# A change to a kernel

A Trainium2 kernel in raw Bass. Each change is traced through the code before it is run; then its result is given, and at the end why.

## The inputs

From the reference program:

~~~python
D_MODEL = 1024
BATCH = 1
SEQ = 512
DEPTH = 1
CHUNK = 64
N_MEM = 256
EPS = 1e-6
NEG_INF = -1e30
N_NORMS = 6
BRANCH_DIM = D_MODEL // 2
N_BRANCH = 3
HEAD_DIM = 64
A_Q_HEADS = BRANCH_DIM // HEAD_DIM
A_KV_HEADS = 2
A_GROUP = A_Q_HEADS // A_KV_HEADS
A_Q_DIM = A_Q_HEADS * HEAD_DIM
A_KV_DIM = A_KV_HEADS * HEAD_DIM
WINDOW = 128
WINDOW_CHUNKS = WINDOW // CHUNK
ATT_BLOCK = 128
SGU_CHUNK = 128
SGU_GROUPS = 4
SGU_DIM = BRANCH_DIM
SGU_GROUP_DIM = SGU_DIM // SGU_GROUPS
POOL_WINDOWS = (2, 4, 8, 16)
POOL_GROUPS = 4
POOL_DIM = BRANCH_DIM
POOL_GROUP_DIM = POOL_DIM // POOL_GROUPS
IN_SIZES = (A_Q_DIM, A_KV_DIM, A_KV_DIM, SGU_DIM, SGU_DIM, POOL_DIM, N_BRANCH * D_MODEL)
IN_DIM = A_Q_DIM + 2 * A_KV_DIM + 2 * SGU_DIM + POOL_DIM + N_BRANCH * D_MODEL
MEM_HEADS = 4
MEM_HEAD_DIM = 128
MEM_DIM = MEM_HEADS * MEM_HEAD_DIM
D_FF = 4 * D_MODEL
MLA_HEADS = 8
MLA_Q_RANK = 384
MLA_KV_RANK = 256
MLA_NOPE_DIM = 64
MLA_ROPE_DIM = 32
MLA_V_DIM = 64
FOX_HEADS = 8
def setup_inputs(seed=0):
    out = dict(first_inputs(seed))
    for name, value in second_inputs(seed + 1).items():
        if name != "x":
            out[name + "_2"] = value
    return out
def setup_inputs(seed=0):
    import zlib
    import numpy as np
    out = dict(_drawn_inputs(seed))
    spreads = {}
    factors = {'attn_sinks': 8.0,
     'b_ada_2': 8.0,
     'norm1_g_2': 8.0,
     'mla_qa_g_2': 8.0,
     'mla_kva_g_2': 8.0,
     'w_uq_2': 4.902,
     'mla_q_g_2': 8.0,
     'mla_k_g_2': 8.0,
     'fox_q_g_2': 8.0,
     'fox_k_g_2': 8.0,
     'b_f_2': 4.184,
     'norm2_g_2': 8.0}
    for name, (base, spread) in spreads.items():
        noise = np.random.default_rng([zlib.crc32(name.encode()), seed]).standard_normal(out[name].shape)
        drawn = base * np.exp(spread * noise) if base else spread * noise
        out[name] = __import__('jax').numpy.asarray(drawn.astype(out[name].dtype))
    for name, factor in factors.items():
        out[name] = (out[name] * factor).astype(out[name].dtype)
    return out
~~~

## The kernel

This version passes the check below. Parts that the changes do not touch are left out, as marked.

~~~python
import math
from contextlib import ExitStack
import numpy as np
import concourse.bass as bass
from concourse import mybir
F32 = mybir.dt.float32
U32 = mybir.dt.uint32
I32 = mybir.dt.int32
ALU = mybir.AluOpType
ACT = mybir.ActivationFunctionType
AX_X = mybir.AxisListType.X
P = 128
SEQ = 512
NT = SEQ // P
HALVES = 2
TH = NT // HALVES
W = TH * P
D = 1024
KB = D // P
N_MEM = 256
EPS = 1e-6
FAR = 1e30
FF_BLOCKS = 32
# ... lines 24 to 39 left out
PH = 2
# ... lines 41 to 63 left out
COLS = {}
_at = 0
for _name, _n in (("c", 8), ("g0", 8), ("g1", 8), ("g2", 8), ("g3", 8), ("g4", 8), ("g5", 8),
                  ("g_mem", 8), ("pool_scale", 4), ("qa_g", 3), ("kva_g", 2), ("norm1_g", 8)):
    COLS[_name] = slice(_at, _at + _n)
    _at += _n
N_COLS = _at
ROWS = {}
_at = 0
for _name, _n in (("sinks", 8), ("b_f", 8), ("mla_q_g", QK), ("mla_k_g", QK), ("fox_q_g", 64), ("fox_k_g", 64)):
    ROWS[_name] = slice(_at, _at + _n)
    _at += _n
N_ROWS = _at
CST = {"ident": slice(0, 128), "mask_band": slice(128, 384), "mask_causal": slice(384, 896),
       "inv_freq": slice(896, 912), "iota": slice(912, 944), "tri": slice(944, 1072), "nibble": slice(1072, 1104),
       "place": slice(1104, 1112), "group": slice(1112, 1128)}
N_CST = 1128
STREAM = (("sgu_v", 4), ("pool_c", 4), ("sgu_u", 4), ("v_attn", 1), ("q_attn", 4), ("k_attn", 1),
          ("gate0", 8), ("branch0", 4), ("gate1", 8), ("branch1", 4), ("gate2", 8), ("branch2", 4),
          ("out", 8), ("kv_mem_k", 4), ("kv_mem_v", 4), ("q_mem", 4), ("o_mem", 4), ("up", 32), ("down", 32),
          ("cq_ckv", 5), ("misc", 1), ("fox_v", 4), ("uq", 3), ("ukv", 2), ("fox_q", 4), ("fox_k", 4), ("o2", 8), ("pq", 16))
N_CHUNKS = sum(n for _, n in STREAM)
FIRST_CHUNK = {}
_at = 0
for _name, _n in STREAM:
    FIRST_CHUNK[_name] = _at
    _at += _n
ORDER = [list(range(N_CHUNKS)),
# ... lines 92 to 101 stand in the diff
    for _name, _n in OUTS:
        if _h and _name in ONCE:
            continue
        LIN[_h][_name] = _at
        _at += _n
    LIN[_h]["end"] = _at
# ... lines 108 to 119 stand in the diff
          "norm2", "up", "down", "norm3", "cq", "lat", "fox_qk", "turn", "mla", "fturn", "fox", "o2", "h2", "pq", "end")
MAGIC = 12582912.0
TWO_PI_A = 6.28125
TWO_PI_B = 0.0019350051879882812
TWO_PI_C = 2 * math.pi - TWO_PI_A - TWO_PI_B
class Steps:
    def __init__(self, eng, own):
        self.eng, self.own, self.count = eng, own, {}
    def __call__(self, ins, sem=None):
        sem = self.own if sem is None else sem
# ... lines 130 to 133 left out
class Pace:
    HEAD, BOTH, TAIL, BEHIND = 2.6, 3.6, 1.9, 6.0
    def __init__(self):
        self.mark, self.lin = {}, []
    def at(self, hf, stage, part=0.0):
# ... lines 139 to 141 left out
    def dot(self, n):
        if n >= HALF_ROWS:
            return math.inf
        first = self.mark[0, "pq"] + 12.0
# ... lines 146 to 150 left out
        last = HALF_ROWS - 1 - V_LAG
        return self.dot(V_LAG + min(i, last)) + max(i - last, 0) * self.TAIL + self.BEHIND
class Between:
    def __init__(self, work):
        self.work, self.next = work, next(work)
    def until(self, now):
        while self.next is not None and self.next <= now:
            self.next = next(self.work, None)
    def rest(self):
# ... lines 160 to 165 left out
    for hf in range(HALVES):
# ... lines 167 to 194 left out
def build(nc, T, out):
    plan = attention_plan()
    pace = Pace()
    with ExitStack() as ctx:
# ... lines 199 to 214 left out
        xT = region(X0, KB, W)
        hT = region(H0, KB, W)
        zT = region(Z0, KB, W)
        sqT = region(S0, KB, W)
# ... lines 219 to 237 left out
        kmT = region(F0, 4, N_MEM)
        vm = region(F0 + 1024, 2, 512)
        qmT = region(F0 + 4704, 4, W)
        ymT = region(F0 + 5728, 4, W)
        hid = region(F0, FF_BLOCKS, W)
# ... lines 243 to 262 left out
        mod = region(U0, 6, D)
        memT = region(U0 + 6144, KB, N_MEM)
# ... lines 265 to 274 left out
        gate2 = sb("gate2", [P, D])
        onehot = sb("onehot", [P, 2 * TOPK * TOPK])
        cand = sb("cand", [P, TOPK * TOPK])
        cols = sb("cols", [P, N_COLS])
        rows = sb("rows", [P, N_ROWS])
        cst = sb("cst", [P, N_CST])
        ones = sb("ones", [P, P])
# ... lines 282 to 298 left out
        mod_cols = sm(2 * KB)
# ... lines 300 to 322 left out
        def row_of(hf, s):
            return mod[:, 2 + s, :] if hf == 0 else rows_b[:, s, :]
# ... lines 325 to 328 left out
        kmT_d = nc.dram_tensor("kmT_d", (P, 4, N_MEM), F32).ap()
        vm_d = nc.dram_tensor("vm_d", (P, 2, 512), F32).ap()
        rows_d = nc.dram_tensor("rows_d", (1, 3 * D), F32).ap()
        x2_d = nc.dram_tensor("x2_d", (P, TH, D), F32).ap()
        psum_all = ctx.enter_context(nc.psum_tensor("bank", [P, 8 * 512], F32))
        psum = [psum_all[:, i * 512:(i + 1) * 512] for i in range(8)]
        turn_bank, y_bank = psum[4], psum[6:8]
        o_bank, pt_bank, s_bank = psum[0], (psum[1], psum[2]), (psum[3], psum[5])
        rbc = psum[5][:, 0:W]
        names = ("consts_in cols_in rows_in x_in mem_in sgu_in sgu_back cnt_in ada_b_in pos_in sub_in rows_back gn2_in mem_back mla_back fox_back "
# ... lines 339 to 345 stand in the diff
                 "u_used gl_ready w_ready idx_turned idxT_ready w_turned wide_ready v_used y_freed y_ready stored "
                 "act_own dve_own").split()
        S = {n: sem(n) for n in names}
        w_landed = [sem(f"w_landed{i}") for i in range(RING)]
        ada_landed = [sem(f"ada_landed{i}") for i in range(ADA_RING)]
        u_landed = [sem(f"u_landed{i}") for i in range(U_BUFS)]
        v_landed = [sem(f"v_landed{i}") for i in range(V_BUFS)]
        block = ctx.enter_context(nc.Block())
        @block.sync
        def _(sp):
            w = T["w_stream"]
            done = [0]
            def weights(hf, first, last):
                for c in ORDER[hf]:
                    if first <= c < last:
# ... lines 361 to 365 left out
            sp.dma_start(cols[:, :], T["cols"]).then_inc(S["cols_in"], 16)
            o2, pq = FIRST_CHUNK["o2"], FIRST_CHUNK["pq"]
            for hf in range(HALVES):
                if hf == 0:
                    weights(0, 0, o2 + RING - 1)
                else:
                    weights(1, 0, 4)
                    sp.wait_ge(S["lin_evacuated"], LIN[0]["end"])
                    sp.dma_start(region(Z0, 1024), T["sgu_rows"].to_broadcast([P, 1024])).then_inc(S["sgu_back"], 16)
# ... lines 375 to 377 left out
                    sp.wait_ge(S["lin_evacuated"], LIN[1]["out"])
                    sp.wait_ge(S["mem_saved"], 32)
                    sp.dma_start(kmT, kmT_d).then_inc(S["mem_back"], 16)
                    sp.dma_start(vm, vm_d).then_inc(S["mem_back"], 16)
                    weights(1, FIRST_CHUNK["out"] + RING + 1, FIRST_CHUNK["fox_v"])
                    sp.wait_ge(S["lin_evacuated"], LIN[1]["down"] + KB)
# ... lines 384 to 398 left out
                else:
                    sp.wait_ge(S["rows_saved"], 16)
                    sp.dma_start(region(F0 + 2048, 3 * D), rows_d.to_broadcast([P, 3 * D])).then_inc(S["rows_back"], 16)
                sp.dma_start(sub_keys, T["sub_keys"]).then_inc(S["sub_in"], 16)
                if hf == 0:
                    sp.wait_ge(S["lin_evacuated"], LIN[0]["o2"])
                    sp.dma_start(xT, T["xT"][1]).then_inc(S["x_in"], 16)
# ... lines 406 to 419 left out
        def _(gp):
            gp.memset(ones[:, :], 1.0).then_inc(S["ones_ready"], 1)
            gp.memset(eps[:, :], EPS).then_inc(S["ones_ready"], 1)
            gp.memset(w_wide[:, :], 0.0).then_inc(S["wide_zero"], 1)
            gp.memset(region(U0, 6 * D), 0.0).then_inc(S["acc_zero"], 1)
            gp.dma_start(memT, T["memT"]).then_inc(S["mem_in"], 16)
            gp.dma_start(region(Z0, 1024), T["sgu_rows"].to_broadcast([P, 1024])).then_inc(S["sgu_in"], 16)
            gp.dma_start(w_pool, T["w_pool"]).then_inc(S["sgu_in"], 16)
            gp.dma_start(w_spT, T["w_spT"]).then_inc(S["sgu_in"], 16)
            gp.dma_start(inv_cnt[:, :, :].rearrange("p a b -> p (a b)"), T["inv_cnt"].to_broadcast([P, 4 * POOL_PAD])).then_inc(S["cnt_in"], 16)
            gp.dma_start(rows[:, :], T["rows"].to_broadcast([P, N_ROWS])).then_inc(S["rows_in"], 16)
            gp.dma_start(pos_i[:, :], T["positions"]).then_inc(S["pos_in"], 16)
            gp.wait_ge(S["acc_zero"], 1)
            gp.dma_start(mod[0:1, :, :].rearrange("p a b -> p (a b)"), T["b_ada"]).then_inc(S["ada_b_in"], 16)
            for p in range(48):
                if p >= ADA_RING:
                    gp.wait_ge(S["ada_used"], p - ADA_RING + 1)
                k, s = p // 6, p % 6
                gp.dma_start(ada_ring[:, p % ADA_RING, :], T["w_ada"][k * P:(k + 1) * P, s * D:(s + 1) * D]).then_inc(ada_landed[p % ADA_RING], 16)
            gp.wait_ge(S["lin_evacuated"], LIN[0]["cq"])
            gp.dma_start(mod[:, 0, :], T["norm2_g"].to_broadcast([P, D])).then_inc(S["gn2_in"], 16)
            gp.wait_ge(S["gain2_ready"], 1)
            gp.dma_start(rows_d, mod[0:1, 2:5, :].rearrange("p a b -> p (a b)")).then_inc(S["rows_saved"], 16)
# ... lines 443 to 480 left out
        def _(pe):
# ... lines 482 to 484 left out
            clock = [0.0]
            experts_now = [None]
            mm = pe.matmul
            EARLY, LATE, FIRST = 4.0, 5.0, 4.0
            def tick(us):
                clock[0] += us
                if experts_now[0] is not None:
                    experts_now[0].until(clock[0] - LATE)
            def fill():
                if experts_now[0] is not None:
                    experts_now[0].until(clock[0] + EARLY)
# ... lines 496 to 506 left out
            def bank():
                n = lin[0] - 3
                if n > 0:
                    pe.wait_ge(S["lin_evacuated"], n)
                lin[0] += 1
                return psum[(lin[0] - 1) % 4]
            def results(ins, n=1):
                ins.then_inc(S["lin_ready"], n)
                pace.lin += [clock[0]] * n
            def linear_fm(src, n_chunks, kb=KB, first_wait=None):
                for c in range(n_chunks):
                    w = take()
                    for m in range(KB // kb):
                        b = bank()
                        for k in range(kb):
                            if first_wait is not None and c == 0 and m == 0:
                                first_wait(k)
                            last = mmw(b[:, 0:W], w[:, (m * kb + k) * P:(m * kb + k + 1) * P], src[:, k, :],
                                       start=k == 0, stop=k == kb - 1)
                        results(last)
                    release[0] += 1
                    tick(3.55)
            def tok_chunks(banks, src, c0, c1, n_chunks, width, kb=KB, first_wait=None):
                for c in range(c0, c1):
                    w = take()
                    for kk in range(kb // n_chunks):
                        k = c * (kb // n_chunks) + kk
                        if first_wait is not None:
                            first_wait(k)
                        for t in range(TH):
                            last = mmw(banks[t][:, 0:width], src[:, k, t * P:(t + 1) * P], w[:, kk * width:(kk + 1) * width],
                                       start=k == 0, stop=k == kb - 1)
                    release[0] += 1
                    tick(3.55)
                return last
            def linear_tok(src, n_chunks, width, kb=KB, first_wait=None):
                banks = [bank() for _ in range(TH)]
                results(tok_chunks(banks, src, 0, n_chunks, n_chunks, width, kb, first_wait), TH)
            norms = [0]
# ... lines 546 to 582 stand in the diff
            def attend(hf, kind, each, q_of, k_of, v_of):
                units, dv, ends = plan[hf, kind]["units"], plan[hf, kind]["dv"], plan[hf, kind]["ends"]
                n = len(units)
                pe.wait_ge(S["lin_evacuated"], lin[0])
                def turned_room(r):
                    if r >= 2:
                        pe.wait_ge(S["pt_copied"], r - 1)
                for i in range(n + 6):
                    if i < n:
# ... lines 592 to 596 left out
                        mm(s_bank[u % 2][:, 0:nk], q_of(x), k_of(x, b0 * P, nk), start=True, stop=True).then_inc(S["s_ready"], 1)
                        if i == 1:
                            fill()
# ... lines 600 to 676 left out
            def dense(hf):
# ... lines 678 to 681 left out
                if hf == 0:
# ... lines 683 to 685 left out
                    tok_chunks(banks, x0T, 0, 2, 4, 512, first_wait=x0_block)
                    pe.wait_ge(S["ones_ready"], 2)
                    sums(KB, b=b_sums)
                    results(tok_chunks(banks, x0T, 2, 4, 4, 512, first_wait=x0_block), TH)
# ... lines 690 to 692 left out
                    linear_fm(hT, 4, first_wait=h_block)
                else:
                    linear_tok(hT, 4, 512, first_wait=h_block)
# ... lines 696 to 704 left out
                pe.wait_ge(S["q_zero"], hf + 1)
                if hf:
                    pe.wait_ge(S["prev_ready"], 1)
# ... lines 708 to 714 left out
                for g in range(4):
                    b = bank()
                    for t in range(TH):
                        last = mm(b[:, t * P:(t + 1) * P], vS[:, t, g * P:(g + 1) * P], w_spT[:, g, :], start=True, stop=True)
                    results(last)
                pe.wait_ge(S["pooled_ready"], 4 * (hf + 1))
                for g in range(4):
                    b = bank()
                    results(mm(b[:, 0:W], w_pool[:, g, :], cT[:, g, POOL_PAD:], start=True, stop=True))
                tick(4.0)
                for n, y in enumerate((yaT, uT, ycT)):
                    mark(f"branch{n}")
                    linear_fm(hT, 8)
                    if n == 1:
                        pe.wait_ge(S["yb_ready"], 4 * (hf + 1))
                    if n == 2:
                        pe.wait_ge(S["lin_evacuated"], LIN[hf]["pooled"] + 4)
                    linear_fm(y, 4, kb=4)
                mark("out")
# ... lines 734 to 750 stand in the diff
                       lambda x: qmT[:, x["h"], x["tl"] * P:(x["tl"] + 1) * P],
                       lambda x, k0, nk: kmT[:, x["h"], 0:nk],
                       lambda x, b: vm[:, b, x["h"] * P:(x["h"] + 1) * P])
# ... lines 754 to 779 stand in the diff
                for m in range(KB):
                    b = bank()
                    for q in range(4):
                        w = take()
                        for k in range(KB):
                            last = mmw(b[:, 0:W], w[:, k * P:(k + 1) * P], hid[:, q * KB + k, :],
                                       start=q == 0 and k == 0, stop=q == 3 and k == KB - 1)
                        release[0] += 1
# ... lines 788 to 795 stand in the diff
                sums(3)
                sums(2, first=3)
                banks = [bank() for _ in range(TH)]
                tok_chunks(banks, hT, 0, 2, 4, 512)
                spread()
                results(tok_chunks(banks, hT, 2, 4, 4, 512), TH)
                spread()
                h_seen[0] += KB
                mark("lat")
                def linear_latent(first, nb, width):
                    ws = []
                    for half in range(2):
                        banks = [bank() for _ in range(TH)]
                        for k in range(nb):
                            if half == 0:
                                ws.append(take())
                            for t in range(TH):
                                last = mmw(banks[t][:, 0:width], cqT[:, first + k, t * P:(t + 1) * P],
                                           ws[k][:, half * width:(half + 1) * width], start=k == 0, stop=k == nb - 1)
                        results(last, TH)
                    release[0] += nb
                    tick(nb * 3.3)
                pe.wait_ge(S["cqn_ready"], 5 * hf + 3)
                linear_latent(0, 3, 384)
                pe.wait_ge(S["cqn_ready"], 5 * hf + 5)
# ... lines 821 to 900 left out
                pe.wait_ge(S["lin_evacuated"], LIN[hf]["pq"])
                pe.wait_ge(S["sub_in"], 16 * (hf + 1))
                def key_scores(h):
                    pe.wait_ge(S["lin_evacuated"], LIN[hf]["pq"] + ((2, 6)[h] if h < 2 else 4 * h))
# ... lines 905 to 924 left out
        def _(ac):
# ... lines 926 to 932 left out
            def evac(dst, func=ACT.Copy, width=512, rows_=P, src=None, **kw):
                b = ready()
                s = b[0:rows_, 0:width] if src is None else src(b)
                ac.activation(dst, s, func, **kw).then_inc(S["lin_evacuated"], 1)
            def squares(src_of, nb, wait=None, sq=sqT):
                for k in range(nb):
                    if wait is not None:
                        wait(k)
                    ac.activation(sq[:, k, :], src_of(k), ACT.Square).then_inc(S["sq_ready"], 1)
            norms = [0]
            def norm_std(width, std=std):
                norms[0] += 1
                b = ready(between=False)
                if norms[0] > 1:
                    ac.wait_ge(S["diag_ready"], norms[0] - 1)
                ac.activation(std, b[:, 0:TH], ACT.Sqrt, scale=1.0 / width, bias=eps[:, 0:1]).then_inc(S["lin_evacuated"], 1)
            def attend(hf, kind, dst):
                units, ends = plan[hf, kind]["units"], plan[hf, kind]["ends"]
                n = len(units)
                for i in range(n + 6):
                    until(hf, kind, i / (n + 6))
                    if i < n:
# ... lines 955 to 960 left out
                        ac.activation(probs[:, u % 3, 0:nk], s_bank[u % 2][:, 0:nk], ACT.Exp, scale=-1.0,
                                      bias=neg_m[:, pr, x["h"]:x["h"] + 1],
# ... lines 963 to 966 left out
                    if 2 <= i <= n + 1:
# ... lines 968 to 973 left out
                        ac.activation(probsT[:, u % 2, 0:nk], pt_bank[x["r"] % 2][:, 0:nk], ACT.Copy).then_inc(S["pt_copied"], 1)
                    if i in ends:
                        x = ends[i]
                        ac.wait_ge(S["pt_ready"], x["ro"] + 1)
                        ac.activation(dst[:, 0:4, x["tl"] * P:(x["tl"] + 1) * P],
                                      pt_bank[x["ro"] % 2][:, :].rearrange("p (a b) -> p a b", a=4), ACT.Copy).then_inc(S["pt_copied"], 1)
# ... lines 980 to 986 left out
            def widen(h):
# ... lines 988 to 995 left out
                ac.activation(w_wide[:, lo:lo + PER_HEAD * step].rearrange("p (i w) -> p i w", i=PER_HEAD)[:, :, 0:P]
                              .rearrange("p i (s c) -> p i s c", s=N_CG)[:, :, :, 0:GT],
                              turn_bank[:, at_:at_ + P].rearrange("p (s i a) -> p i s a", s=N_CG, i=PER_HEAD),
                              ACT.Copy).then_inc(S["wide_ready"], 1)
# ... lines 1000 to 1010 left out
            experts_now = Between(experts())
            def until(hf, stage, part=0.0):
                if hf:
                    experts_now.until(pace.at(hf, stage, part))
            def dense(hf):
                if hf == 0:
                    ac.dma_start(xT, T["xT"][0]).then_inc(S["x_in"], 16)
# ... lines 1018 to 1023 left out
                    ac.activation(silu_c, cols[:, COLS["c"]], ACT.Sigmoid).then_inc(S["sig_c"], 1)
# ... lines 1025 to 1042 left out
                ac.activation(std, rstd, ACT.Sqrt, scale=1.0 / 512, bias=eps[:, 0:1]).then_inc(S["vstd_ready"], 1)
                for t in range(TH):
                    evac(v1[:, 1 + t, :], width=P)
                until(hf, "qkv", 0.2)
                for j in range(4):
                    b = ready()
                    ac.activation(q1T[0:64, j, :], b[0:64, 0:W], ACT.Copy, scale=-0.125)
                    ac.activation(q1T[64:128, 4 + j, :], b[64:128, 0:W], ACT.Copy, scale=-0.125).then_inc(S["lin_evacuated"], 1)
                evac(k1T[:, P:], width=W)
                until(hf, "band")
                attend(hf, "band", yaT)
                for g in range(4):
                    evac(spT[:, g, :], width=W)
                for g in range(4):
                    evac(ycT[:, g, :], width=W, scale=cols[:, COLS["pool_scale"]][:, g:g + 1])
                for n in range(3):
                    if n == 0:
                        ac.wait_ge(S["yb_ready"], 4 * (hf + 1))
                    else:
                        ac.wait_ge(S["merged_ready"], 3 * KB * hf + KB * n)
                    for k in range(KB):
                        until(hf, f"branch{n}", k / 12)
                        evac(gates[:, k, :], ACT.Sigmoid, width=W)
# ... lines 1066 to 1087 stand in the diff
                    ac.wait_ge(S["lin_evacuated"], lin[0])
                    ac.dma_start(kmT_d, kmT).then_inc(S["mem_saved"], 16)
# ... lines 1090 to 1121 stand in the diff
                    b = ready()
                    ac.activation(sqT[:, k, :], b[:, 0:W], ACT.Square).then_inc(S["sq_ready"], 1)
                    ac.activation(cqT[:, k, :], b[:, 0:W], ACT.Copy).then_inc(S["lin_evacuated"], 1)
                for t in range(TH):
                    evac(misc_tok[:, t, :], width=40)
                norm_std(384)
                norm_std(256)
                until(hf, "cq", 0.7)
                for t in range(TH):
                    evac(v_fox[:, t, :])
                ac.wait_ge(S["fl_arg"], hf + 1)
                ac.activation(fl_b, fl_b, ACT.Exp, scale=-1.0).then_inc(S["fl_exp"], 1)
                ac.wait_ge(S["fl_exp"], 2 * hf + 1)
                ac.activation(fl_b, fl_b, ACT.Ln, bias=ones[:, 0:1]).then_inc(S["fl_exp"], 1)
# ... lines 1136 to 1139 left out
                def tok_squares(n, src, width):
                    if n >= 1:
                        ac.wait_ge(S["tok_ss"], 4 * hf + n)
                    ac.wait_ge(S["lin_evacuated"], lin[0])
                    ac.activation(sq_tok[:, 0:TH * HEADS * width].rearrange("p (a d) -> p a d", d=width), src, ACT.Square)\
                      .then_inc(S["tok_std"], 1)
                def tok_std(n, width):
                    ac.wait_ge(S["tok_ss"], 4 * hf + n + 1)
                    ac.activation(r_tok, ss_tok, ACT.Sqrt, scale=1.0 / width, bias=eps[:, 0:1]).then_inc(S["tok_std"], 1)
# ... lines 1149 to 1182 left out
                if hf == 0:
                    ac.wait_ge(S["lin_evacuated"], lin[0])
# ... lines 1185 to 1193 left out
                if hf == 0:
                    ac.wait_ge(S["lin_evacuated"], lin[0])
# ... lines 1196 to 1208 left out
                for t in range(TH):
# ... lines 1210 to 1213 left out
                    ac.activation(o2_tok[:, t, :], x_tok[:, t, :], ACT.Square, accum_out=std[:, t:t + 1]).then_inc(S["h2_sq"], 1)
                    ac.wait_ge(S["h2_sq"], g + 1)
                    ac.activation(rstd[:, t:t + 1], std[:, t:t + 1], ACT.Sqrt, scale=1.0 / D, bias=eps[:, 0:1]).then_inc(S["h2_std"], 1)
# ... lines 1217 to 1233 left out
                assert lin[0] == LIN[hf]["end"]
            for hf in range(HALVES):
                dense(hf)
            ac.wait_ge(S["lin_evacuated"], LIN[1]["end"])
            for t in range(TH):
                for half in range(2):
                    ac.activation(psum[2 * t + half][:, :], h2_b[:, t, half * 512:(half + 1) * 512], ACT.Copy).then_inc(S["h2_copied"], 1)
            experts_now.rest()
        @block.vector
        def _(ve):
            st = Steps(ve, S["dve_own"])
            norms = [0]
            def evacuated(n):
                experts_now.until(pace.lin[n - 1])
                ve.wait_ge(S["lin_evacuated"], n)
            def spread(sums_out, std=std, rstd=rstd):
                norms[0] += 1
                ve.wait_ge(S["lin_evacuated"], sums_out + 1)
                st(ve.reciprocal(rstd, std))
                st(ve.tensor_tensor(diag[:, :, :], ident.unsqueeze(1).to_broadcast([P, TH, P]),
                                    rstd.unsqueeze(2).to_broadcast([P, TH, P]), ALU.mult), S["diag_ready"])
                ve.wait_ge(S["rbc_ready"], norms[0])
# ... lines 1256 to 1272 stand in the diff
                    ada(ada_done[0])
                    ada_done[0] += 1
            def ada(a):
                s = a % 6
                if a == 0:
                    ve.wait_ge(S["ada_b_in"], 16)
                if s == 0:
                    st(ve.tensor_copy(c_now, silu_c[:, a // 6:a // 6 + 1]))
                ve.wait_ge(ada_landed[a % ADA_RING], 16 * (a // ADA_RING + 1))
                st(ve.scalar_tensor_tensor(mod[:, s, :], ada_ring[:, a % ADA_RING, :], c_now[:, 0:1], mod[:, s, :],
                                           ALU.mult, ALU.add), S["ada_used"])
            def attend(hf, kind):
# ... lines 1285 to 1288 left out
                for i in range(n + 5):
                    until(hf, kind, i / (n + 6))
                    if i < n:
# ... lines 1292 to 1298 left out
                        if kind == "band":
                            st(ve.tensor_tensor_reduce(out=s[:, 0:nk], in0=s[:, 0:nk], in1=cst[:, CST["mask_band"]][:, 256 - nk:256],
                                                       scale=1.0, scalar=3.0e38, op0=ALU.add, op1=ALU.min, accum_out=mx[:, pr, h:h + 1]))
# ... lines 1302 to 1328 left out
            def route(n):
# ... lines 1330 to 1333 left out
                ve.wait_ge(S["lin_evacuated"], LIN[hf]["pq"] + ks_out(h, t % TH) + 1)
# ... lines 1335 to 1387 left out
            def weigh(k):
                ve.wait_ge(S["gate_exp"], k + 1)
                g3 = gate_w[:, k % 2, :].rearrange("p (h s) -> p h s", h=PH)
# ... lines 1391 to 1447 left out
            experts_now = Between(experts())
            BEHIND = dict.fromkeys(("band", "mem", "lat", "fox_qk", "turn", "mla", "fturn", "fox"), 10.0)
            def until(hf, stage, part=0.0):
                if hf:
                    experts_now.until(pace.at(hf, stage, part) - BEHIND.get(stage, 0.0))
            def dense(hf):
# ... lines 1454 to 1468 left out
                else:
                    ve.wait_ge(S["lin_evacuated"], LIN[0]["end"])
# ... lines 1471 to 1473 left out
                    st(ve.tensor_copy(v1[:, 0, :], v_prev[:, :]), S["prev_ready"])
# ... lines 1475 to 1483 left out
                for t in range(TH):
                    evacuated(lin["sgu_v"] + t + 1)
                    sq = region(S0 + 2048 + 512 * t, 512)
# ... lines 1487 to 1526 left out
                for g in range(4):
                    evacuated(lin["sp"] + g + 1)
                    sp = spT[:, g, :].rearrange("p (t i) -> p t i", t=TH)
                    st(ve.tensor_tensor(sp, sp, b_sp_row[:, g, :].unsqueeze(1).to_broadcast([P, TH, P]), ALU.add))
                    st(ve.tensor_tensor(uT[:, g, :], uT[:, g, :], spT[:, g, :], ALU.mult), S["yb_ready"])
                for n in range(3):
# ... lines 1533 to 1535 left out
                    for k in range(KB):
                        until(hf, f"branch{n}", (8 + k / 2) / 12)
                        evacuated(lin[f"branch{n}"] + k + 1)
                        if n == 0:
                            st(ve.tensor_tensor(merged[:, k, :], gates[:, k, :], sqT[:, k, :], ALU.mult), S["merged_ready"])
                        else:
                            st(ve.tensor_tensor(sqT[:, k, :], gates[:, k, :], sqT[:, k, :], ALU.mult))
# ... lines 1543 to 1579 stand in the diff
                    a3 = ang.rearrange("p (t n) -> p t n", t=NT)
                    st(ve.tensor_tensor(a3, pos_f.unsqueeze(2).to_broadcast([P, NT, ROPE_HALF]),
                                        cst[:, CST["inv_freq"]].unsqueeze(1).to_broadcast([P, NT, ROPE_HALF]), ALU.mult))
                    st(ve.tensor_scalar(turns, ang, 1.0 / (2 * math.pi), MAGIC, ALU.mult, ALU.add))
                    st(ve.tensor_scalar(turns, turns, -MAGIC, None, ALU.add))
                    for part in (TWO_PI_A, TWO_PI_B, TWO_PI_C):
                        st(ve.scalar_tensor_tensor(ang, turns, -part, ang, ALU.mult, ALU.add))
                    lim = 3.1415925
                    st(ve.tensor_scalar(sin_t, ang, lim, -lim, ALU.min, ALU.max))
                    st(ve.tensor_scalar(cos_t, ang, math.pi / 2, None, ALU.add))
                    st(ve.tensor_scalar(turns, cos_t, math.pi, -2 * math.pi, ALU.is_gt, ALU.mult))
                    st(ve.tensor_tensor(cos_t, cos_t, turns, ALU.add))
# ... lines 1592 to 1595 left out
                spread(lin["ss_latent"])
                for k in range(3):
                    st(ve.scalar_tensor_tensor(cqT[:, k, :], cqT[:, k, :], cols[:, COLS["qa_g"]][:, k:k + 1], rbc,
                                               ALU.mult, ALU.mult), S["cqn_ready"])
                spread(lin["ss_latent"] + 1)
                for k in range(2):
                    st(ve.scalar_tensor_tensor(cqT[:, 3 + k, :], cqT[:, 3 + k, :], cols[:, COLS["kva_g"]][:, k:k + 1], rbc,
# ... lines 1603 to 1623 left out
                def rotate(src):
                    x1, x2 = src[:, :, :, 64:80], src[:, :, :, 80:96]
# ... lines 1626 to 1705 left out
def lay_out(i):
# ... lines 1707 to 1732 left out
    cols = np.concatenate([col(g("c_2")[0])] + [col(gn[k]) for k in range(6)] +
# ... lines 1734 to 1771 left out
~~~

## The check

Each version is built for the chip and then run in the instruction-level simulator with its race detector on. The run must end, and the outputs must be finite and agree with the reference within bounds. A version can fail by a data race, a semaphore race, a deadlock, NaN or inf, wrong values, a read of memory that it has not written, or a refusal by the build. The simulator fills memory that was never written with NaN and refuses most reads of bytes that still belong to an earlier tile.

## Change 1, to the kernel above

~~~diff
--- before.py
+++ after.py
@@ -92,10 +92,12 @@
          [c for c in range(N_CHUNKS) if not FIRST_CHUNK["kv_mem_k"] <= c < FIRST_CHUNK["q_mem"]]]
 OUTS = (("ss0", 1), ("sgu_v", 2), ("ss_mem", 1), ("pool_c", 4), ("sgu_u", 4), ("v_attn", 2), ("q_attn", 4), ("k_attn", 1), ("sp", 4), ("pooled", 4),
         ("gate0", 8), ("branch0", 8), ("gate1", 8), ("branch1", 8), ("gate2", 8), ("branch2", 8), ("out", 8), ("ss1", 1),
-        ("kv_mem_k", 4), ("ss2", 1), ("kv_mem_v", 2), ("q_mem", 4), ("o_mem", 8), ("ss3", 1), ("mod_cols", 1), ("ss4", 1), ("mod_rows", 8), ("up", 32), ("down", 8), ("ss5", 1), ("ss6", 1),
+        ("kv_mem_k", 4), ("kv_mem_v", 2), ("q_first", 2), ("ss2", 1), ("q_mem", 2), ("o_mem", 8), ("ss3", 1), ("mod2", 2), ("mod3", 2), ("mod4", 2),
+        ("up_first", 2), ("ss4", 1), ("up", 30), ("down", 8), ("ss5", 1), ("mod_cols", 1), ("mod5", 2), ("ss6", 1),
         ("cq", 5), ("misc", 2), ("ss_latent", 2), ("fox_v", 2), ("uq", 4), ("ukv", 4), ("fox_q", 2), ("fox_k", 2), ("fcum", 1),
         ("kT", 4), ("qT", 4), ("fkT", 4), ("fqT", 4), ("x_tok", 4), ("o2", 4), ("ss_next", 1), ("h2T", 4), ("pq", 32))
-ONCE = ("ss0", "ss_mem", "kv_mem_k", "kv_mem_v", "mod_cols", "mod_rows", "ss_next")
+ONCE = ("ss0", "ss_mem", "kv_mem_k", "kv_mem_v", "mod_cols", "mod2", "mod3", "mod4", "mod5", "ss_next")
+FIRST_OUTS = 2
 LIN = [{}, {}]
 _at = 0
 for _h in range(HALVES):
@@ -108,12 +110,14 @@
 SQUARES = [{}, {}]
 _at = 0
 for _h in range(HALVES):
-    for _name, _n in (("x0", 8), ("mem", 8), ("z1", 8), ("x1", 8), ("z2", 8), ("x2", 8), ("z3", 8), ("x3", 8), ("latent", 5), ("next", 8)):
+    for _name, _n in (("x0", 8), ("mem", 8), ("z1", 8), ("x1", 4), ("z2", 8), ("x2", 4), ("z3", 8), ("x3", 4), ("latent", 5), ("next", 8)):
         if _h and _name in ("x0", "mem", "next"):
             continue
         SQUARES[_h][_name] = _at
         _at += _n
-ADDED = {key: n + 1 for n, key in enumerate(((0, "z1"), (0, "z2"), (0, "z3")))}
+ADDED = {(h, name): 5 * h + n + 1 for h in range(HALVES) for n, name in enumerate(("z1", "x1", "z2", "x2", "z3"))}
+def out_at(lin, first, rest, k):
+    return lin[first] + k if k < FIRST_OUTS else lin[rest] + k - FIRST_OUTS
 def ks_out(h, t):
     return (2 if h == 0 else 4 * h + 4 if h < HEADS - 1 else 4 * h + 2) + t
 STAGES = ("norm0", "sgu", "qkv", "band", "sp", "branch0", "branch1", "branch2", "out", "norm1", "q_mem", "mem", "o_mem",
@@ -339,7 +343,7 @@
                  "vfox_back x2_back mem_saved kv_saved mla_saved rows_saved x2_saved "
                  "w_used x0_ready lin_ready lin_evacuated sq_ready sq_added diag_ready rbc_ready h_ready mem_ready "
                  "ones_ready acc_zero sig_c x_ready silu_ready v_sq_ready vstd_ready vs_ready wsp_ready yb_ready pooled_ready "
-                 "q_zero prev_ready merged_ready hid_ready ada_used cqn_ready "
+                 "q_zero prev_ready merged_ready qm_ready hid_scaled hid_ready mod_ready ada_used cqn_ready "
                  "s_ready neg_ready p_ready pt_ready pt_copied av_done o_normed sink_arg sink_exp "
                  "fl_arg fl_exp fl_ready ext_ready trig_arg trig_ready gain2_ready tok_sq tok_ss tok_std tok_ready "
                  "h2_sq h2_std h2_ready h2_copied x2_ready routed e_ready gate_arg gate_exp wide_zero "
@@ -546,37 +550,40 @@
             sq_seen = [0]
             def sums_of_added(hf, name):
                 b = bank()
-                for k in (0, KB - 1):
-                    pe.wait_ge(S["sq_ready"], SQUARES[hf][name] + KB)
-                    if k == 0:
-                        pe.wait_ge(S["sq_added"], ADDED[hf, name])
+                n, other = (KB, KB - 1) if name[0] == "z" else (KB // 2, 1)
+                pe.wait_ge(S["sq_ready"], SQUARES[hf][name] + n)
+                pe.wait_ge(S["sq_added"], ADDED[hf, name])
+                for k in (0, other):
                     for t in range(TH):
                         last = mm(b[:, t:t + 1], sqT[:, k, t * P:(t + 1) * P], ones[:, 0:1],
-                                  start=k == 0 and t == 0, stop=k == KB - 1, skip_group_check=True)
-                sq_seen[0] += KB
+                                  start=k == 0 and t == 0, stop=k == other, skip_group_check=True)
+                sq_seen[0] += n
                 results(last)
-            def sums(nb, first=0, sq=sqT, b=None):
+            def sums(nb, first=0, sq=sqT, b=None, each=1):
                 b = bank() if b is None else b
                 for k in range(nb):
-                    sq_seen[0] += 1
+                    if k % each == 0:
+                        sq_seen[0] += 1
                     pe.wait_ge(S["sq_ready"], sq_seen[0])
                     for t in range(TH):
                         last = mm(b[:, t:t + 1], sq[:, first + k, t * P:(t + 1) * P], ones[:, 0:1],
                                   start=k == 0 and t == 0, stop=k == nb - 1, skip_group_check=True)
                 results(last)
-            def spread():
+            def spread(may_fill=False):
                 norms[0] += 1
-                fill()
+                if may_fill:
+                    fill()
                 pe.wait_ge(S["diag_ready"], norms[0])
                 mm(rbc, ones[:, :], diag[:, :, :], start=True, stop=True).then_inc(S["rbc_ready"], 1)
-            def norm(added=None):
-                if added in ADDED:
-                    sums_of_added(*added)
-                else:
-                    sums(KB)
-                spread()
-                clock[0] += 8.0
+            def norm(hf, name):
+                sums_of_added(hf, name)
+                spread(True)
+                clock[0] += 6.0
                 fill()
+            def mod_row(s):
+                for half in range(2):
+                    b = bank()
+                    results(mm(b[:, :], ones[:, :], mod[:, s, half * 512:(half + 1) * 512], start=True, stop=True))
             h_seen = [0]
             def h_block(k):
                 pe.wait_ge(S["h_ready"], h_seen[0] + k + 1)
@@ -734,17 +741,24 @@
                 pe.wait_ge(S["merged_ready"], 3 * KB * (hf + 1))
                 linear_fm(merged, 8)
                 mark("norm1")
-                norm((hf, "z1"))
-                if hf == 0:
+                if hf == 0:
+                    sums_of_added(hf, "z1")
                     pe.wait_ge(S["mem_ready"], KB)
-                    linear_fm(memT, 4)
-                norm()
-                if hf == 0:
+                    linear_fm(memT, 1)
+                    spread()
+                    linear_fm(memT, 3)
                     linear_tok(memT, 4, 512)
+                else:
+                    norm(hf, "z1")
                 mark("q_mem")
-                linear_fm(hT, 4, first_wait=h_block)
+                linear_fm(hT, FIRST_OUTS, first_wait=h_block)
+                sums_of_added(hf, "x1")
+                linear_fm(hT, 1)
+                spread()
+                linear_fm(hT, 1)
                 h_seen[0] += KB
                 mark("mem")
+                pe.wait_ge(S["qm_ready"], 4 * (hf + 1))
                 if hf:
                     pe.wait_ge(S["mem_back"], 32)
                 attend(hf, "mem", 2.2,
@@ -754,26 +768,21 @@
                 mark("o_mem")
                 linear_fm(ymT, 4, kb=4)
                 mark("norm2")
-                norm((hf, "z2"))
-                if hf == 0:
+                if hf == 0:
+                    sums_of_added(hf, "z2")
                     pe.wait_ge(S["ada_used"], 48)
-                    b = bank()
-                    for j in range(2 * KB):
-                        last = mm(b[:, j:j + 1], mod[:, 0:2, :].rearrange("p a b -> p (a b)")[:, j * P:(j + 1) * P], ones[:, 0:1],
-                                  start=True, stop=True)
-                    results(last)
-                    sums(KB)
-                    for s in range(2, 6):
-                        if s == 4:
-                            spread()
-                        for half in range(2):
-                            b = bank()
-                            results(mm(b[:, :], ones[:, :], mod[:, s, half * 512:(half + 1) * 512], start=True, stop=True))
-                    tick(8.0)
+                    mod_row(2)
+                    spread()
+                    mod_row(3)
+                    mod_row(4)
                 else:
-                    norm()
+                    norm(hf, "z2")
                 mark("up")
-                linear_fm(hT, 32, first_wait=h_block)
+                linear_fm(hT, FIRST_OUTS, first_wait=h_block)
+                sums_of_added(hf, "x2")
+                linear_fm(hT, 1)
+                spread()
+                linear_fm(hT, 32 - FIRST_OUTS - 1)
                 h_seen[0] += KB
                 mark("down")
                 pe.wait_ge(S["hid_ready"], FF_BLOCKS * (hf + 1))
@@ -788,8 +797,18 @@
                         tick(3.55)
                     results(last)
                 mark("norm3")
-                norm((hf, "z3"))
-                norm()
+                norm(hf, "z3")
+                if hf == 0:
+                    b = bank()
+                    for j in range(2 * KB):
+                        last = mm(b[:, j:j + 1], mod[:, 0:2, :].rearrange("p a b -> p (a b)")[:, j * P:(j + 1) * P], ones[:, 0:1],
+                                  start=True, stop=True)
+                    results(last)
+                    mod_row(5)
+                sums(KB, each=2)
+                spread(True)
+                clock[0] += 6.0
+                fill()
                 mark("cq")
                 linear_fm(hT, 5, first_wait=h_block)
                 linear_tok(hT, 1, 40)
@@ -1066,22 +1085,30 @@
                     for k in range(KB):
                         until(hf, f"branch{n}", (8 + k / 2) / 12)
                         evac(sqT[:, k, :], width=W)
-                def z_evac(k):
+                def z_evac(k, gain):
                     b = ready()
                     ac.activation(sqT[:, k, :], b[:, 0:W], ACT.Square).then_inc(S["sq_ready"], 1)
-                    ac.activation(zT[:, k, :], b[:, 0:W], ACT.Copy).then_inc(S["lin_evacuated"], 1)
-                def residual_squares(k):
-                    squares(lambda b: xT[:, b, :], KB, wait=lambda b: ac.wait_ge(S["x_ready"], KB * (3 * hf + k) + b + 1))
+                    ac.activation(zT[:, k, :], b[:, 0:W], ACT.Copy, scale=cols[:, COLS[gain]][:, k:k + 1]).then_inc(S["lin_evacuated"], 1)
+                def residual_pair(n, j, gain=None):
+                    ac.wait_ge(S["x_ready"], KB // 2 * (3 * hf + n) + j + 1)
+                    if gain is not None:
+                        for k in (2 * j, 2 * j + 1):
+                            ac.activation(hT[:, k, :], xT[:, k, :], ACT.Copy, scale=cols[:, COLS[gain]][:, k:k + 1]).then_inc(S["h_ready"], 1)
+                    ac.activation(sqT[:, 2 * j:2 * j + 2, :], xT[:, 2 * j:2 * j + 2, :], ACT.Square).then_inc(S["sq_ready"], 1)
+                def mod_row(s):
+                    for half in range(2):
+                        evac((gate2[:, half * 512:(half + 1) * 512] if s == 5 else mod[:, s, half * 512:(half + 1) * 512]))
                 ac.wait_ge(S["merged_ready"], 3 * KB * (hf + 1))
                 for k in range(KB):
                     until(hf, "out", k / KB)
-                    z_evac(k)
+                    z_evac(k, "g1")
                 norm_std(D)
                 if hf == 0:
-                    for j in range(4):
-                        evac(kmT[:, j, :], width=N_MEM)
-                residual_squares(0)
-                norm_std(D)
+                    evac(kmT[:, 0, :], width=N_MEM)
+                for j in range(KB // 2):
+                    residual_pair(0, j, "g2")
+                    if hf == 0 and j < 3:
+                        evac(kmT[:, j + 1, :], width=N_MEM)
                 if hf == 0:
                     for j in range(2):
                         evac(vm[:, j, :])
@@ -1090,32 +1117,50 @@
                     ac.dma_start(vm_d, vm).then_inc(S["mem_saved"], 16)
                 until(hf, "q_mem")
                 for j in range(4):
+                    if j == FIRST_OUTS:
+                        norm_std(D)
                     evac(qmT[:, j, :], width=W, scale=-1.0 / math.sqrt(128))
                 attend(hf, "mem", ymT)
                 for k in range(KB):
                     until(hf, "o_mem", k / KB)
-                    z_evac(k)
+                    z_evac(k, "g3")
                 until(hf, "norm2")
                 norm_std(D)
                 if hf == 0:
-                    evac(mod_cols, width=2 * KB)
-                residual_squares(1)
-                norm_std(D)
-                if hf == 0:
-                    for s in range(2, 6):
-                        for half in range(2):
-                            evac((gate2[:, half * 512:(half + 1) * 512] if s == 5 else mod[:, s, half * 512:(half + 1) * 512]))
+                    mod_row(2)
+                for j in range(KB // 2):
+                    residual_pair(1, j, "g4")
+                    if hf == 0 and j in (0, 2):
+                        mod_row(3 + j // 2)
                 if hf == 0:
                     ac.wait_ge(S["mem_saved"], 32)
+                def square_hid(k):
+                    ac.wait_ge(S["hid_scaled"], FF_BLOCKS * hf + k + 1)
+                    ac.activation(hid[:, k, :], hid[:, k, :], ACT.Square).then_inc(S["hid_ready"], 1)
+                behind = 5
                 for k in range(FF_BLOCKS):
                     until(hf, "up", k / FF_BLOCKS)
+                    if k == FIRST_OUTS:
+                        norm_std(D)
                     evac(hid[:, k, :], ACT.Relu, width=W)
+                    if k >= behind:
+                        square_hid(k - behind)
+                for k in range(FF_BLOCKS - behind, FF_BLOCKS):
+                    square_hid(k)
                 for k in range(KB):
                     until(hf, "down", k / KB)
-                    z_evac(k)
+                    z_evac(k, "g5")
                 norm_std(D)
-                residual_squares(2)
+                for j in range(KB // 2):
+                    residual_pair(2, j)
+                    if hf == 0 and j == 2:
+                        evac(mod_cols, width=2 * KB)
+                if hf == 0:
+                    mod_row(5)
                 norm_std(D)
+                for k in range(KB):
+                    ac.wait_ge(S["mod_ready"], KB * hf + k + 1)
+                    ac.activation(hT[:, k, :], hT[:, k, :], ACT.Identity, bias=mod_cols[:, k:k + 1]).then_inc(S["h_ready"], 1)
                 until(hf, "cq")
                 for k in range(5):
                     until(hf, "cq", k / 10)
@@ -1256,17 +1301,26 @@
             def scale_blocks(dst, src, gain, nb, sem_):
                 for k in range(nb):
                     st(ve.scalar_tensor_tensor(dst[:, k, :], src[:, k, :], gain[:, k:k + 1], rbc, ALU.mult, ALU.mult), sem_)
-            def add_squares(hf, name):
+            def add_squares(hf, name, of):
                 for k in range(KB - 1):
+                    experts_now.until(pace.lin[LIN[hf][of] + k])
                     ve.wait_ge(S["sq_ready"], SQUARES[hf][name] + k + 1)
                     if k:
                         st(ve.tensor_tensor(sqT[:, 0, :], sqT[:, 0, :], sqT[:, k, :], ALU.add),
                            S["sq_added"] if k == KB - 2 else None)
-            def residual(gain, sums_out):
+            def add_pairs(hf, name):
+                for j in range(KB // 2):
+                    ve.wait_ge(S["sq_ready"], SQUARES[hf][name] + j + 1)
+                    if j:
+                        st(ve.tensor_tensor(sqT[:, 0:2, :], sqT[:, 0:2, :], sqT[:, 2 * j:2 * j + 2, :], ALU.add),
+                           S["sq_added"] if j == KB // 2 - 1 else None)
+            def residual(sums_out):
                 spread(sums_out)
-                for k in range(KB):
-                    st(ve.scalar_tensor_tensor(zT[:, k, :], zT[:, k, :], gain[:, k:k + 1], rbc, ALU.mult, ALU.mult))
-                    st(ve.tensor_tensor(xT[:, k, :], xT[:, k, :], zT[:, k, :], ALU.add), S["x_ready"])
+                r = rbc.unsqueeze(1).to_broadcast([P, 2, W])
+                for j in range(KB // 2):
+                    k2 = slice(2 * j, 2 * j + 2)
+                    st(ve.tensor_tensor(zT[:, k2, :], zT[:, k2, :], r, ALU.mult))
+                    st(ve.tensor_tensor(xT[:, k2, :], xT[:, k2, :], zT[:, k2, :], ALU.add), S["x_ready"])
             ada_done = [0]
             def ada_to(n):
                 while ada_done[0] < n:
@@ -1543,37 +1597,37 @@
                             st(ve.tensor_tensor(merged[:, k, :], merged[:, k, :], sqT[:, k, :], ALU.add), S["merged_ready"])
                 if hf == 0:
                     ada_to(42)
-                if (hf, "z1") in ADDED:
-                    add_squares(hf, "z1")
+                add_squares(hf, "z1", "out")
                 until(hf, "out", 0.95)
-                residual(cols[:, COLS["g1"]], lin["ss1"])
+                residual(lin["ss1"])
+                add_pairs(hf, "x1")
+                evacuated(lin["ss2"] + 1)
                 spread(lin["ss2"])
-                scale_blocks(hT, xT, cols[:, COLS["g2"]], KB, S["h_ready"])
+                for j in range(4):
+                    evacuated(out_at(lin, "q_first", "q_mem", j) + 1)
+                    st(ve.tensor_tensor(qmT[:, j, :], qmT[:, j, :], rbc, ALU.mult), S["qm_ready"])
                 if hf == 0:
                     ada_to(48)
                 until(hf, "mem")
                 attend(hf, "mem")
-                if (hf, "z2") in ADDED:
-                    add_squares(hf, "z2")
+                add_squares(hf, "z2", "o_mem")
                 until(hf, "norm2")
-                residual(cols[:, COLS["g3"]], lin["ss3"])
+                residual(lin["ss3"])
+                add_pairs(hf, "x2")
+                evacuated(lin["ss4"] + 1)
                 spread(lin["ss4"])
-                scale_blocks(hT, xT, cols[:, COLS["g4"]], KB, S["h_ready"])
                 for k in range(FF_BLOCKS):
                     until(hf, "up", (k + 1) / FF_BLOCKS)
-                    evacuated(lin["up"] + k + 1)
-                    st(ve.tensor_tensor(hid[:, k, :], hid[:, k, :], hid[:, k, :], ALU.mult), S["hid_ready"])
-                if (hf, "z3") in ADDED:
-                    add_squares(hf, "z3")
+                    evacuated(out_at(lin, "up_first", "up", k) + 1)
+                    st(ve.tensor_tensor(hid[:, k, :], hid[:, k, :], rbc, ALU.mult), S["hid_scaled"])
+                add_squares(hf, "z3", "down")
                 until(hf, "norm3")
-                residual(cols[:, COLS["g5"]], lin["ss5"])
+                residual(lin["ss5"])
                 if hf == 0:
                     evacuated(lin["mod_cols"] + 1)
                     st(ve.scalar_tensor_tensor(mod_cols[:, KB:], mod_cols[:, KB:], 1.0, cols[:, COLS["norm1_g"]], ALU.add, ALU.mult))
                 spread(lin["ss6"])
-                for k in range(KB):
-                    st(ve.scalar_tensor_tensor(hT[:, k, :], xT[:, k, :], mod_cols[:, KB + k:KB + k + 1], rbc, ALU.mult, ALU.mult))
-                    st(ve.tensor_scalar(hT[:, k, :], hT[:, k, :], mod_cols[:, k:k + 1], None, ALU.add), S["h_ready"])
+                scale_blocks(hT, xT, mod_cols[:, KB:], KB, S["mod_ready"])
                 if hf == 0:
                     ve.wait_ge(S["pos_in"], 16)
                     st(ve.tensor_copy(pos_f, pos_i[:, :]))
~~~

### Trace

1. The diff, in order.
- `OUTS`/`ONCE`/`LIN`: bank outputs reordered, with `q_first` and `up_first` split off and the mod rows moved.
- `SQUARES`/`ADDED`: x groups take 4 increments; five sums per half.
- Semaphores `qm_ready`, `hid_scaled`, `mod_ready` added.
- PE: `sums_of_added`, `sums(each=)`, `spread`, `norm`, `mod_row`; the order in norm1, q_mem, norm2, up and norm3. Touches sqT, psum[0..3], and rbc in psum[5].
- ACT: gain folded into `z_evac`, `residual_pair` writes hT and sqT, squares of hid, bias add into hT.
- DVE: `add_squares`, `add_pairs`, paired `residual`, late multiplication by rbc of qmT and hid.

2. Do the three output orders agree? PE in half 0 after `out`: ss1; kv_mem_k 1, then 3; kv_mem_v 2; q 2; ss2; q 2; o_mem 8; ss3; mod2, mod3, mod4 at 2 each; up 2; ss4; up 1+29; down 8; ss5; mod_cols; mod5 2; ss6. `OUTS` lists the same. ACT: `norm_std`, kmT 0, kmT 1..3 after pairs 0..2, vm, q 0 and 1, `norm_std`, q 2 and 3. Then o_mem, `norm_std`, `mod_row(2)`, row 3 after pair 0, row 4 after pair 2, hid 0 and 1, `norm_std`, hid 2..31, down, `norm_std`, mod_cols after pair 2, `mod_row(5)`, `norm_std`. All match. Half 1 drops exactly the `ONCE` names. `out_at` maps k=0,1 to the first group, k=2 to rest+0, and k=31 to up+29, the last of 30.

3. Do the square counts match? ACT raises `sq_ready` by 8 for z and by 4 for x. PE adds n=8 for z and 4 for x; norm3's `sums(KB, each=2)` raises `sq_seen` at k=0,2,4,6, so 4. `SQUARES` has the same totals. `sq_added` rises once per group: at k=6 in `add_squares`, and at j=3 in `add_pairs`. The order z1,x1,z2,x2,z3 gives 1..5, then 6..10, equal to `5*h+n+1`.

4. Are all eight squares summed? For z, block 0 accumulates 1..6, and PE uses 0 and 7. For x, blocks 0:2 accumulate 2:4, 4:6 and 6:8, and PE uses `(0, 1)`. Both are complete. `start` falls at k=0,t=0 and `stop` at k=other; by the Trainium skill's PSUM page, later columns with clear bits overwrite, so t=1 starts clean.

5. Can ACT overwrite sqT during a sum? `residual_pair` waits on x_ready, which DVE raises after `spread`, after the evacuated z sum. The next `z_evac` follows the x sum's `norm_std` on ACT, whose wait covers the PE reads and DVE adds.

6. hT is now written by ACT earlier. Are old PE readers finished? For g2, ACT has evacuated `out`, issued after every gate matmul. For g4, it has evacuated o_mem, after q_mem. `h_ready` gets 8 from `residual_pair` for q and 8 for up, and 8 from the Identity loop. PE's `h_block` adds k+1 to `h_seen`, which advances by 8 each use. The x3 pairs pass no gain, so they add none. At norm3 DVE's `scale_blocks` into hT follows evacuated ss6, hence follows the up matmuls.

7. Could rbc be overwritten while in use? `spread` on PE waits `diag_ready`, which DVE raises after its earlier rbc reads. Memory attention uses psum[5] as `s_bank[1]`; PE first does `pe.wait_ge(S["qm_ready"], 4 * (hf + 1))`, so the four qmT multiplies are complete. During up nothing else on PE uses psum[5], and down waits for 32 `hid_ready`, each behind its rbc multiply. This suspicion, the sharpest one, closes.

8. Does ACT hang in up? At k=5 it evacuates block 5, then waits for `hid_scaled` 1. DVE needs ss4's std (ACT k=2) and rbc. PE issues up 0,1, ss4, block 2, then `spread`; block 2 needs only three-back evacuations. The chain runs without block 5. At k=31 ACT squares block 26, and the tail does 27..31.

9. Norm1 in half 0: index a is ss1, a+1 is kmT 0, then `spread`. ACT evacuates a and a+1 and waits for x_ready 1, which DVE can raise after PE's `spread`. PE's a+5 bank needs evacuation of a+1 in the four-bank ring, already given. q_first needs 8 `h_ready`, reached after pair 3, whose preceding evac a+4 PE issues without help. Norm2: `spread` comes after mod2, before ACT's pair 0; mod3 and mod4 wait only for earlier banks.

10. Are mod rows still intact at norm3? mod[:,0:2] and mod[:,5] are now read after down. The printed overwrite, `gp.dma_start(mod[:, 0, :]...)`, waits for `LIN[0]["cq"]`, which lies after mod_cols. hid lives from F0. Other tenants of U0 are in omitted lines. `mod_row` evacuates half 0 into columns that the second matmul does not read, after its own `lin_ready`.

11. mod_cols on ACT: written by evac, read as bias. DVE waits for mod_cols evacuated, then raises `mod_ready`, on which ACT waits. The read is ordered, and in half 1 too.

12. Mathematics. Gain folded before the rbc multiply commutes. q scales per token, and rbc is positive, so relu(y)·r squared equals the old value. The modulation is x·(1+s)·g·r plus shift, as before. `residual` takes z and one PSUM operand broadcast to [P,2,W], within the rule of one PSUM input for VectorE. `Copy` with a per-partition scale already serves ycT; Identity with a [P,1] bias fits the ACTIVATE form.

13. x_ready counts: DVE raises 4 per residual, and the waits use `KB // 2 * (3 * hf + n) + j + 1`; the last is 24. Any other x_ready user would be in omitted lines.

14. Expert interleaving: `add_squares` calls `experts_now.until` at PE times, as `evacuated` does; PE's block is built first, so `pace.lin` is full. In half 1 a changed schedule might make a cycle, but the expert bodies are omitted and no printed line shows one.

15. Weighing: order, counts, buffers and arithmetic all close. The riskiest new access is the late rbc read against attention's use of psum[5], closed by the `qm_ready` wait. The remaining doubt is the expert interleave and hidden aliases. The forecast is a pass.

Verdict before the run: it passes the check (chance of passing: 82 in 100).

### Result

The version passed the check. It also gave the right result on a Trainium2 chip.

## Why change 1 passed

A near version deadlocked:

~~~text
DeadlockException: Deadlock detected!
simulate(): machine quiescent with 11 timeline(s) still parked — deadlock:
  Core 0: DVE waits for ACT, ACT waits for DVE.
  Core 0: DVE is stuck at I-17257 (TensorTensor, kernel.py:1308): sq_ready (Sem127) is 91 and must be >= 92. ACT I-13892 (Activation, kernel.py:1090) would add 1, but comes 1 instruction after I-13890, where ACT is stuck; 14 more instructions would add to it.
  Core 0: ACT is stuck at I-13890 (Activation, kernel.py:1005): u_used (Sem183) is 152 and must be >= 160. DVE I-20368 (ISA, kernel.py:1439) would add 1, but comes 11 instructions after I-17257, where DVE is stuck; 359 more instructions would add to it.
[cut]
~~~

From that version to this one:

~~~diff
--- before.py
+++ after.py
@@ -1302,6 +1302,7 @@
                 for k in range(nb):
                     st(ve.scalar_tensor_tensor(dst[:, k, :], src[:, k, :], gain[:, k:k + 1], rbc, ALU.mult, ALU.mult), sem_)
-            def add_squares(hf, name):
+            def add_squares(hf, name, of):
                 for k in range(KB - 1):
+                    experts_now.until(pace.lin[LIN[hf][of] + k])
                     ve.wait_ge(S["sq_ready"], SQUARES[hf][name] + k + 1)
                     if k:
@@ -1597,5 +1598,5 @@
                 if hf == 0:
                     ada_to(42)
-                add_squares(hf, "z1")
+                add_squares(hf, "z1", "out")
                 until(hf, "out", 0.95)
                 residual(lin["ss1"])
@@ -1610,5 +1611,5 @@
                 until(hf, "mem")
                 attend(hf, "mem")
-                add_squares(hf, "z2")
+                add_squares(hf, "z2", "o_mem")
                 until(hf, "norm2")
                 residual(lin["ss3"])
@@ -1620,5 +1621,5 @@
                     evacuated(out_at(lin, "up_first", "up", k) + 1)
                     st(ve.tensor_tensor(hid[:, k, :], hid[:, k, :], rbc, ALU.mult), S["hid_scaled"])
-                add_squares(hf, "z3")
+                add_squares(hf, "z3", "down")
                 until(hf, "norm3")
                 residual(lin["ss5"])
~~~

The easiest break is half 1's interleaving of expert work. ACT runs it among the `z_evac` calls of down; DVE's share must keep up. The passing version puts `experts_now.until(pace.lin[LIN[hf][of] + k])` before each square wait of `add_squares`, so DVE first issues the expert work due by that output's PE time, the same index `evacuated` would use.

The near version lacks that line. Half 0's squares total 65, and half 1's z3 starts at 65+8+4+8+4 = 89. DVE's wait for 92 is therefore k=2 of `add_squares(1, "z3")`. With the count at 91, ACT sits one instruction before the missing square's supplier, wanting `u_used` 160 at 152. DVE's next increment comes 11 instructions after its own stuck wait. Each queue holds the other's supplier behind its wait.

The kernel before the change limited `ADDED` to half 0, where neither `until` runs experts, so half 1 had no such early square waits. The rule comes from the code and message: before a blocking wait, an in-order queue must issue the work its supplier needs. The expert bodies are left out; the message supplies that link.

The trace in hindsight. The forecast was right. No single step decided it: steps 2 to 13 closed counts, order and arithmetic, but the actual hazard is in step 14. That step saw the new `experts_now.until` call, yet said "no printed line shows one" and left the cycle as a doubt resting on omitted expert bodies; step 15 ranked `psum[5]` above it.

Step 8 is false in "needs only three-back evacuations": `n = lin[0] - 3` is a count, so output L needs outputs through L-4, four back, as step 9 uses. Its conclusion stands.

Steps 10 and 13 rested partly on omitted lines. The pass settles, for this run, the doubts about expert interleaving, U0 tenants and other `x_ready` users; the chip result was also right.

To carry over. When a change adds per-block waits to a queue that also interleaves background work, check before each wait that this queue has already issued the background work its supplier needs, especially in the half where that work is active.
